# A change to a kernel

A Trainium2 kernel in Tile. Each change is traced through the code before it is run; then its result is given, and at the end why.

## The inputs

From the reference program:

~~~python
D_MODEL = 1024
BATCH = 1
SEQ = 1024
DEPTH = 2
CHUNK = 64
POOL_WINDOWS = (2, 4, 8, 16)
POOL_GROUPS = len(POOL_WINDOWS)
D_POOL = D_MODEL // 2
POOL_GW = D_POOL // POOL_GROUPS
D_CONV = D_MODEL // 2
CONV_WIDTH = 31
D_IN_EVEN = D_POOL + 2 * D_CONV
D_MIX_EVEN = D_POOL + D_CONV
SGU_LEN = 2 * CHUNK
SGU_HEADS = 4
D_SGU = D_MODEL
SGU_HD = D_SGU // SGU_HEADS
D_FF = 2816
FFN_CONV_WIDTH = 3
N_EVEN = (DEPTH + 1) // 2
N_ODD = DEPTH // 2
EPS = 1e-6
kernel_name = "pool_conformer_sgu_convffn_hybrid"
_first_inputs = setup_inputs
~~~

The reference program's inputs, by name, type and shape:

~~~text
x: float32 [1, 1024, 1024]
ev_w_in: float32 [1, 1024, 1536]
ev_pool_w: float32 [1, 4, 128, 128]
ev_pool_scale: float32 [1, 512]
ev_conv_w: float32 [1, 31, 512]
ev_conv_b: float32 [1, 512]
ev_cn_g: float32 [1, 512]
ev_cn_b: float32 [1, 512]
ev_w_out: float32 [1, 1024, 1024]
od_w_in: float32 [1, 1024, 2048]
od_vn_g: float32 [1, 1024]
od_vn_b: float32 [1, 1024]
od_w_s: float32 [1, 4, 128, 128]
od_b_s: float32 [1, 4, 128]
od_w_out: float32 [1, 1024, 1024]
ffn_w_up: float32 [2, 1024, 5632]
ffn_conv_w: float32 [2, 3, 5632]
ffn_conv_b: float32 [2, 5632]
ffn_w_down: float32 [2, 2816, 1024]
mix_norm_g: float32 [2, 1024]
ffn_norm_g: float32 [2, 1024]
final_norm_g: float32 [1024]
~~~

## The kernel

This version passes the check below. Parts that the changes do not touch are left out, as marked.

~~~python
# ... lines 1 to 4 stand in the diff
from concourse import mybir
from concourse._compat import with_exitstack
# ... lines 7 to 12 stand in the diff
P = 128
D = 1024
S = 1024
HS = S // 2
KT = D // P
DP = 512
WINDOWS = (2, 4, 8, 16)
CW = 31
DFF = 2816
NF = DFF // P
NB = 2
# ... lines 24 to 30 left out
NORM_LAG = ((8, 10), (6, 3), (7, 2), (0, 0))
# ... lines 32 to 34 left out
for _name, _w in (
    ("mix_g", 2 * KT),
    ("ffn_g", 2 * KT),
    ("fin_g", KT),
# ... lines 39 to 45 left out
    ("fconv_w", 2 * 3 * 2 * NF),
    ("fconv_b", 2 * 2 * NF),
):
    COLS[_name] = _n
    _n += _w
NCOLS = _n
@with_exitstack
def trunk_kernel(ctx: ExitStack, tc: tile.TileContext, a: dict, out: bass.AP):
    nc = tc.nc
# ... lines 55 to 68 stand in the diff
        return HS if h < 2 else HS // 2
    def half(h):
        lo = h * HS if h < 2 else HS + (h - 2) * HS // 2
        return slice(lo, lo + width(h))
    pend = []
    def later(n, fn):
        pend.append([n, fn])
    def tick(n=1):
        for p in pend:
            p[0] -= n
        while True:
            due = [p for p in pend if p[0] <= 0]
            if not due:
# ... lines 82 to 87 stand in the diff
    nc.vector.memset(ones, 1.0)
    mean_c = const.tile([P, 1], F32, name="mean_c")
    nc.vector.memset(mean_c, 1.0 / DP)
    mhalf = const.tile([P, 4], F32, name="mhalf")
    nc.vector.memset(mhalf, -0.5)
    inv_cnt = const.tile([P, 16], F32, name="inv_cnt")
    for t in range(16):
        nc.gpsimd.memset(inv_cnt[:, t : t + 1], 1.0 / (t + 1))
    table = const.tile([P, 1], F32, name="table")
    nc.scalar.activation(table, ones, AF.Sigmoid)
    g0 = const.tile([P, KT], F32, name="g0")
    nc.scalar.dma_start(g0, cols_d[:, COLS["mix_g"] : COLS["mix_g"] + KT])
    cols = const.tile([P, NCOLS], F32, name="cols")
    def col(name, i):
        c = COLS[name] + i
        return cols[:, c : c + 1]
    def split(src, H, L, leng=None):
# ... lines 105 to 115 stand in the diff
        return load_split(w_d, [P, KT, P], name, leng=leng)
    def mm3(outs, wH, wL, xs, first, last):
        for o, (xH, xL) in zip(outs, xs):
            nc.tensor.matmul(o, wH, xH, start=first, stop=False)
            nc.tensor.matmul(o, wH, xL, start=False, stop=False)
        for o, (xH, xL) in zip(outs, xs):
            nc.tensor.matmul(o, wL, xH, start=False, stop=last)
        tick(sum(o.shape[-1] for o in outs) / HS)
    def gemm_half(o, W, act, h, ks=range(KT)):
        for k in ks:
            mm3([o], W[0][:, k], W[1][:, k], [act[k][h]], k == 0, k == KT - 1)
    def gemm(W, act, name):
        pt = ps2(f"p_{name}")
        for k in range(KT):
            mm3(pt, W[0][:, k], W[1][:, k], act[k], k == 0, k == KT - 1)
        return pt
    def gemm_pair(Ws, act, name):
        pts = [[None, None] for _ in range(2)]
        for h in range(2):
            for i in range(2):
                pts[i][h] = ps(f"p_{name}{i}_{h}")
                gemm_half(pts[i][h], Ws[i], act, h)
        return pts
# ... lines 139 to 167 left out
    class Norm:
        def __init__(self, gname, goff, name, pool=npool, tags=("acc", "sq")):
            self.g, self.off, self.name, self.pool, self.tags = gname, goff, name, pool, tags
            self.acc = [{} for _ in range(4)]
        def feed(self, k, h, eng=nc.vector):
            n = f"{self.name}{k}{h}"
            acc = self.acc[h]
            sq = self.pool.tile([P, width(h)], F32, tag=self.tags[eng in acc], name=f"sq_{n}", bufs=2)
            nc.scalar.activation(sq, x[k][:, half(h)], AF.Square)
            if eng in acc:
                eng.tensor_tensor(acc[eng], acc[eng], sq, op=ALU.add)
            else:
                acc[eng] = sq
        def apply(self, h, fn, d0, d1):
            n = f"{self.name}{h}"
            def stats():
                st = ps(f"st_{n}")
                token_sums(st, list(self.acc[h].values()))
                r = rstd(st, width(h) // P, 1.0 / D, n)
                later(d1, lambda: fn(h, bcast(r, n)))
            later(d0, stats)
        def to(self, act):
            def fn(h, rb):
                for k in range(KT):
                    hf = npool.tile([P, HS], F32, tag="hf", name=f"hf_{self.name}{k}{h}", bufs=3)
                    nc.vector.scalar_tensor_tensor(
                        hf, x[k][:, half(h)], col(self.g, self.off + k), rb, op0=ALU.mult, op1=ALU.mult
                    )
                    H, L = act_half(act, k, h)
                    split(hf, H, L, nc.vector if k % 2 == 0 else nc.gpsimd)
            return fn
# ... lines 199 to 207 stand in the diff
                o = ps(f"po_{name}{h}{m}")
                for i, k in enumerate(order):
# ... lines 210 to 329 stand in the diff
            nc.gpsimd.memset(gl[c][:, :PAD], 0.0)
        y = [[None, None] for _ in range(4)]
        def conv(c, h, acc):
            def src(k):
                o = PAD + h * HS - (CW - 1 - k)
                return gl[c][:, o : o + HS]
            def w(k):
                return col("conv_w", c * CW + k)
            n = f"{c}{h}"
            nc.scalar.activation(acc, src(CW - 1), AF.Identity, bias=col("conv_b", c), scale=w(CW - 1))
            side = None
            for k in range(NSIDE[c]):
                pr = mp.tile([P, HS], F32, tag="pr" if k else "side", name=f"pr{n}_{k}", bufs=2)
                nc.scalar.activation(pr, src(k), AF.Copy, scale=w(k))
                if side is None:
                    side = pr
                else:
                    nc.gpsimd.tensor_tensor(side, side, pr, op=ALU.add)
            for k in range(CW - 2, NSIDE[c] - 1, -1):
                yield nc.vector.scalar_tensor_tensor(acc, src(k), w(k), acc, op0=ALU.mult, op1=ALU.add)
            if h == 0:
                y[c][0] = mp.tile([P, HS], F32, tag="y", name=f"y{c}0", bufs=4)
            else:
                y[c][1] = gl[c][:, PAD + HS :]
            nc.vector.tensor_tensor(y[c][h], acc, side, op=ALU.add)
        def convs(a_, b_, lead=0):
            runs = [conv(*i, ps("pc%d%d" % i)) for i in (a_, b_)]
            for step in range(lead):
                ins = next(runs[0])
            with tc.issue_after(ins.ins) if lead else nullcontext():
                while runs:
                    runs = [r for r in runs if next(r, None) is not None]
        n0 = [Norm("mix_g", 0, "n0"), Norm("mix_g", 0, "n0", mp, ("side", "pr"))]
        h0 = new_act(KT)
        rb = [mp.tile([P, HS], F32, tag="y", name=f"rb{h}", bufs=4) for h in range(2)]
        warm = ps("warm")
        for i in range(WARM):
            nc.tensor.matmul(warm[:, :P], ident, ident, start=True, stop=True)
# ... lines 368 to 375 stand in the diff
                ks = slice(lo, lo + step)
                nc.sync.dma_start(raw[:, ks], src[:, ks])
                last_split = split(raw[:, ks], W[0][:, ks], W[1][:, ks], nc.vector)
                if not h:
                    for k in range(lo, lo + step):
                        nc.sync.dma_start(x[k][:, half(0)], xT[k * P : (k + 1) * P, half(0)])
            if h:
                for k in range(KT):
                    nc.sync.dma_start(x[k][:, half(1)], xT[k * P : (k + 1) * P, half(1)])
        nc.scalar.dma_start(cols, cols_d)
        nc.sync.dma_start(pw, a["pool_w"].rearrange("g c d -> c g d"))
        for h in range(2):
            for k in range(KT):
                xk, g = x[k][:, half(h)], g0[:, k : k + 1]
                H, L = act_half(h0, k, h)
                made = nc.scalar.activation(H, xk, AF.Copy, scale=g)
                nc.vector.scalar_tensor_tensor(L, xk, g, H.bitcast(F32), op0=ALU.mult, op1=ALU.subtract)
        p0 = []
        def have_rb(h, p):
            nc.scalar.copy(rb[h], p)
            if h == 1:
                glu(0, *p0)
        for h in range(2):
            with tc.issue_after((made if h else last_split).ins):
                for k in range(KT):
                    n0[h].feed(k, h, nc.gpsimd if k % 2 and not h else nc.vector)
            n0[h].apply(h, have_rb, N0LAG[h], 3)
        def w_in(f):
            return wtile(a["ev_in"][f], f"win{f}")
        def glu(c, pv, pg):
            for h in range(2):
                g = gl[c][:, PAD + h * HS : PAD + (h + 1) * HS]
                nc.vector.tensor_tensor(g, pg[h], rb[h], op=ALU.mult)
                nc.scalar.activation(g, g, AF.Sigmoid)
                (nc.gpsimd if c else nc.vector).tensor_tensor(g, g, rb[h], op=ALU.mult)
                nc.vector.tensor_tensor(g, pv[h], g, op=ALU.mult)
        def val_gate(c):
            pv, pg = [gemm(w_in(f), h0, f"vg{f}") for f in (4 + c, 8 + c)]
            glu(c, pv, pg)
        ya = [None] * 4
        def pool_group(g, delay):
# ... lines 417 to 423 stand in the diff
                    nc.gpsimd.memset(u[:, :16], 0.0)
                else:
                    nc.vector.tensor_tensor(u[:, :16], pz[0][:, HS - 16 :], rb[0][:, HS - 16 :], op=ALU.mult)
                nc.vector.tensor_tensor(u[:, 16:], pz[h], rb[h], op=ALU.mult)
                s, width = u, 1
                while width < w:
                    t = npool.tile([P, n], F32, tag="acc", name=f"s{g}{h}_{width}")
                    lo = 16 - w + 2 * width
                    nc.gpsimd.tensor_tensor(t[:, lo:], s[:, lo:], s[:, lo - width : n - width], op=ALU.add)
                    s, width = t, 2 * width
                lo = 16
                if h == 0:
                    nc.gpsimd.tensor_tensor(s[:, 16 : 16 + w], s[:, 16 : 16 + w], inv_cnt[:, :w], op=ALU.mult)
                    lo += w
                nc.scalar.activation(s[:, lo:], s[:, lo:], AF.Copy, scale=1.0 / w)
                nc.gpsimd.tensor_tensor(pa[:, half(h)], s[:, 16:], u[:, 16:], op=ALU.subtract)
            def mix():
# ... lines 441 to 447 stand in the diff
                    nc.scalar.activation(H, p, AF.Copy, scale=sc)
                    nc.vector.scalar_tensor_tensor(L, p, sc, H.bitcast(F32), op0=ALU.mult, op1=ALU.subtract)
            later(delay, mix)
        yb = new_act(4)
        def ln(h, d):
            acc = None
            def center():
                nonlocal acc
                mb = ps(f"mb{h}")
                for c in range(4):
                    nc.tensor.matmul(mb, mean_c.broadcast_to([P, P]), y[c][h], start=c == 0, stop=c == 3)
                for c in range(4):
                    nc.vector.tensor_tensor(y[c][h], y[c][h], mb, op=ALU.subtract)
                    if c == 0:
                        acc = npool.tile([P, HS], F32, tag="acc", name=f"lacc{h}")
                        nc.scalar.activation(acc, y[c][h], AF.Square)
                    else:
                        sq = npool.tile([P, HS], F32, tag="sq", name=f"lsq{c}{h}", bufs=2)
                        nc.scalar.activation(sq, y[c][h], AF.Square)
                        nc.vector.tensor_tensor(acc, acc, sq, op=ALU.add)
                later(d[1], var)
            def var():
                st = ps(f"st_ln{h}")
                token_sums(st, [acc])
                r = rstd(st, 4, 1.0 / DP, f"ln{h}")
                later(d[2], lambda: swish(r))
            def swish(r):
                rb = bcast(r, f"ln{h}")
                for c in range(4):
                    yt = y[c][h]
                    b = col("cn_b", c)
                    nc.vector.scalar_tensor_tensor(yt, yt, col("cn_g", c), rb, op0=ALU.mult, op1=ALU.mult)
                    sg = npool.tile([P, HS], F32, tag="hf", name=f"ysg{c}{h}", bufs=3)
                    nc.scalar.activation(sg, yt, AF.Sigmoid, bias=b)
                    nc.vector.scalar_tensor_tensor(yt, yt, b, sg, op0=ALU.add, op1=ALU.mult)
                    H, L = act_half(yb, c, h)
# ... lines 484 to 490 stand in the diff
        def out_ya():
            for m in range(KT):
                if m % 2 == 0:
                    W = wout(m, slice(0, 4), f"evoa{m}")
                pt = ps2(f"poa{m}")
                for k in (3, 2, 1, 0):
                    mm3(pt, W[0][:, m % 2, k], W[1][:, m % 2, k], ya[k], k == 3, k == 0)
                for h in range(2):
                    nc.vector.tensor_tensor(x[m][:, half(h)], pt[h], x[m][:, half(h)], op=ALU.add)
        def out_yb(h):
            for m in range(KT):
                if m % 2 == 0:
                    W = wout(m, slice(4, 8), f"evob{m}{h}")
                o = ps(f"pob{m}{h}")
                for k in range(4):
# ... lines 506 to 512 stand in the diff
        pool_group(3, 40)
        val_gate(2)
        convs((1, 0), (1, 1))
        pool_group(2, 40)
        convs((2, 0), (2, 1))
        pool_group(1, 40)
        pool_group(0, 31)
        val_gate(3)
        convs((3, 0), (3, 1), LEAD)
        tick(1000)
        ln(0, LN0)
        out_ya()
        ln(1, LN1)
        out_yb(0)
# ... lines 527 to 539 stand in the diff
                out=ws, in_=ws, pattern=[[0, 4], [1, P]], compare_op=ALU.is_ge, fill=0.0, base=0,
                channel_multiplier=-1,
            )
            pt = ps("rows")
            nc.tensor.matmul(
                pt, ones.broadcast_to([P, P]), ws.rearrange("p a b -> p (a b)"), start=True, stop=True
            )
            for j in range(KT):
                q = slice(j // 2 * P, (j // 2 + 1) * P)
                nc.vector.scalar_tensor_tensor(
                    bias[:, j], pt[:, q], col("vn_b", j), bs[:, j // 2], op0=ALU.mult, op1=ALU.add
# ... lines 551 to 557 stand in the diff
        Ws = [wtile(a["od_u"][j], f"odu{j}") for j in range(2)]
        for j, pt in enumerate(gemm_pair(Ws, h2, "odu")):
            evict_u(j, pt)
        later(8, spatial_weights)
        for j in range(2, KT):
            evict_u(j, gemm(wtile(a["od_u"][j], f"odu{j}"), h2, f"odu{j}"))
        v = [[None, None] for _ in range(2)]
        def gate_in(h):
            for ch in range(2):
                pts = [ps(f"pv{h}{ch}_{i}") for i in range(4)]
                for k2 in range(4):
                    src = a["od_in"][k2 * 2 * P : (k2 + 1) * 2 * P, D + ch * HS : D + (ch + 1) * HS]
                    H, L = load_split(src.rearrange("(k p) c -> p k c", p=P), [P, 2, HS], f"wv{h}{ch}{k2}")
                    for kk in range(2):
                        k = 2 * k2 + kk
                        aH, aL = h2[k][h]
                        for n in range(4):
                            o = pts[n]
                            tn = slice(n * P, (n + 1) * P)
                            nc.tensor.matmul(o, aH[:, tn], H[:, kk], start=k == 0, stop=False)
# ... lines 578 to 600 left out
        uv = new_act(KT)
        def spatial(h, j):
            pt = ps(f"psv{h}{j}")
            for n in range(4):
                vs = v[h][j // 4][:, n, (j % 4) * P : (j % 4 + 1) * P]
                nc.tensor.matmul(pt[:, n * P : (n + 1) * P], vs, ws[:, j // 2], start=True, stop=True)
            sv = pt.rearrange("p (n q) -> p n q", q=P)
            nc.vector.scalar_tensor_tensor(
                sv, sv, col("vn_g", j), bias[:, j : j + 1].broadcast_to([P, 4, P]), op0=ALU.mult, op1=ALU.add
            )
            ut = u[j][:, half(h)]
            nc.vector.tensor_tensor(ut, pt, ut, op=ALU.mult)
            H, L = act_half(uv, j, h)
            split(ut, H, L, nc.vector if j % 2 == 0 else nc.gpsimd)
        gate_in(0)
        for j in range(KT):
            later(28 + 4 * j, lambda j=j: spatial(0, j))
        gate_in(1)
        tick(1000)
# ... lines 620 to 638 stand in the diff
    k, f = w.shape
    return np.ascontiguousarray(w.reshape(k // P, P, f // P, P).transpose(2, 1, 0, 3))
def _columns(v):
    return np.ascontiguousarray(v).reshape(-1, P).T
def kernel(**inputs):
    import concourse.bacc as bacc
    from concourse.bass_utils import run_bass_kernel_spmd
    i = {k: np.asarray(v) for k, v in inputs.items()}
    conv_w = i["ev_conv_w"][0].reshape(CW, 4, P).transpose(1, 0, 2)
# ... lines 648 to 661 left out
    arrays = {
        "xT": np.ascontiguousarray(i["x"][0].T),
        "cols": np.ascontiguousarray(np.concatenate([_columns(c) for c in cols], axis=1)),
        "ev_in": _tiles(i["ev_w_in"][0]),
        "pool_w": i["ev_pool_w"][0],
        "ev_out": _tiles(i["ev_w_out"][0]),
        "od_in": i["od_w_in"][0],
        "od_u": _tiles(i["od_w_in"][0][:, :D]),
        "wsT": np.ascontiguousarray(i["od_w_s"][0].transpose(2, 0, 1)),
# ... lines 671 to 680 stand in the diff
    }
    out = nc.dram_tensor("outT", (D, S), F32, kind="ExternalOutput").ap()
    with tile.TileContext(nc, schedule_with_timeline_sim=True) as tc:
        with tc.manual_schedule(engines={mybir.EngineType.PE}):
            trunk_kernel(tc, aps, out)
    r = run_bass_kernel_spmd(nc, [{f"in_{k}": v for k, v in arrays.items()}], core_ids=[0])
    return np.ascontiguousarray(r.results[0]["outT"].T)[None]
~~~

## The check

Each version is built for the chip and then run in the instruction-level simulator with its race detector on. The run must end, and the outputs must be finite and agree with the reference within bounds. A version can fail by a data race, a semaphore race, a deadlock, NaN or inf, wrong values, a read of memory that it has not written, or a refusal by the build. The simulator fills memory that was never written with NaN and refuses most reads of bytes that still belong to an earlier tile. Tile gives a tile its slot at its first write; tiles of one tag take their slots in the order in which the code first writes them, while other ready work may be reordered; a deadlock over slots is found when the kernel is built.

## Change 1, to the kernel above

~~~diff
--- before.py
+++ after.py
@@ -1,4 +1,4 @@
-from contextlib import ExitStack, nullcontext
+from contextlib import ExitStack, contextmanager, nullcontext
 import numpy as np
 import concourse.bass as bass
 import concourse.tile as tile
@@ -7,6 +7,7 @@
 from concourse.masks import make_identity
 F32 = mybir.dt.float32
 F32R = mybir.dt.float32r
+BF16 = mybir.dt.bfloat16
 AF = mybir.ActivationFunctionType
 ALU = mybir.AluOpType
 PSUM = bass.MemoryType.PSUM
@@ -55,14 +56,20 @@
     xT, cols_d = a["xT"], a["cols"]
     const = ctx.enter_context(tc.tile_pool(name="const", bufs=1))
     xpool = ctx.enter_context(tc.tile_pool(name="xpool", bufs=1))
-    hpool = ctx.enter_context(tc.tile_pool(name="hpool", bufs=4 * KT))
-    wr = ctx.enter_context(tc.tile_pool(name="wr", bufs=2))
-    wh = ctx.enter_context(tc.tile_pool(name="wh", bufs=4))
+    actp = ctx.enter_context(tc.tile_pool(name="actp", bufs=28))
     npool = ctx.enter_context(tc.tile_pool(name="npool", bufs=2))
     tiny = ctx.enter_context(tc.tile_pool(name="tiny", bufs=2))
-    psum = ctx.enter_context(tc.tile_pool(name="psum", bufs=8, space=PSUM))
+    now = {}
+    @contextmanager
+    def stage(name, psum):
+        with (
+            tc.tile_pool(name=name, bufs=1, reuse_waits="tile") as mp,
+            tc.tile_pool(name=f"ps_{name}", bufs=psum, space=PSUM, reuse_waits="tile") as pp,
+        ):
+            now.update(mp=mp, pp=pp)
+            yield mp
     def ps(name):
-        return psum.tile([P, HS], F32, tag="pp", name=name)
+        return now["pp"].tile([P, HS], F32, tag="pp", name=name)
     def ps2(name):
         return [ps(f"{name}_{h}") for h in range(2)]
     def width(h):
@@ -82,6 +89,8 @@
                 return
             pend.remove(due[0])
             due[0][1]()
+    zero = const.tile([P, HS], BF16, name="zero")
+    nc.vector.memset(zero, 0.0)
     ident = const.tile([P, P], F32, name="ident")
     make_identity(nc, ident)
     ones = const.tile([P, 1], F32, name="ones")
@@ -105,11 +114,12 @@
         made = nc.scalar.copy(H, src)
         (leng or nc.gpsimd).tensor_tensor(L, src, H.bitcast(F32), op=ALU.subtract)
         return made
-    def load_split(src_ap, shape, name, rawpool=wr, hlpool=wh, rtag="wr", htag="wh", nr=2, nh=4, leng=None):
-        raw = rawpool.tile(shape, F32, tag=rtag, name=f"r_{name}", bufs=nr)
+    def load_split(src_ap, shape, name, leng=None):
+        mp = now["mp"]
+        raw = mp.tile(shape, F32, tag="wr", name=f"r_{name}", bufs=2)
         nc.sync.dma_start(raw, src_ap)
-        H = hlpool.tile(shape, F32R, tag=htag, name=f"H_{name}", bufs=nh)
-        L = hlpool.tile(shape, F32R, tag=htag, name=f"L_{name}", bufs=nh)
+        H = mp.tile(shape, F32R, tag="wh", name=f"H_{name}", bufs=4)
+        L = mp.tile(shape, F32R, tag="wh", name=f"L_{name}", bufs=4)
         split(raw, H, L, leng)
         return H, L
     def wtile(w_d, name, leng=None):
@@ -199,9 +209,10 @@
     def new_act(n):
         return [[None, None] for _ in range(n)]
     def act_half(act, k, h):
-        act[k][h] = [hpool.tile([P, HS], F32R, tag="h", name=f"act{i}{k}{h}") for i in "HL"]
+        t = actp.tile([P, 2, HS], F32R, tag="act", name=f"act{k}{h}")
+        act[k][h] = [t[:, i] for i in range(2)]
         return act[k][h]
-    def out_proj(w_d, act, nxt, nact, name, order=range(KT)):
+    def out_proj(w_d, act, nxt, fin, name, order=range(KT)):
         for h in range(2):
             for m in range(KT):
                 W = wtile(w_d[m], f"{name}{m}_{h}")
@@ -210,120 +221,289 @@
                     mm3([o], W[0][:, k], W[1][:, k], [act[k][h]], i == 0, i == KT - 1)
                 nc.vector.tensor_tensor(x[m][:, half(h)], o, x[m][:, half(h)], op=ALU.add)
                 nxt.feed(m, h)
-            nxt.apply(h, nxt.to(nact), *NORM_LAG[h])
-    evicted = []
-    def ffn(layer, act, hid_pool, nxt, fin, parts):
-        with tc.tile_pool(name=f"ffn{layer}", bufs=1) as fp:
-            def wup(j):
-                return [wtile(a["w_up"][layer, part * NF + j], f"u{layer}_{part}_{j}") for part in range(2)]
-            def up(j):
-                z = []
-                if j == 0:
-                    pts = gemm_pair(wup(j), act, f"u{layer}_{j}")
+            nxt.apply(h, fin, *NORM_LAG[h])
+    def new_set():
+        return actp.tile([P, 2, HS], F32R, tag="act", name="set")
+    def put_set(sets, p, src, leng):
+        t = new_set()
+        nc.scalar.copy(t[:, 0], src)
+        leng.tensor_tensor(t[:, 1], src, t[:, 0].bitcast(F32), op=ALU.subtract)
+        sets[p].append((t[:, 0], t[:, 1]))
+    BUFS = {"raw": 4, "S": 2, "hl": 6, "z": 3}
+    def buf(tag, shape, dtype, name):
+        if tag == "m":
+            return npool.tile(shape, dtype, tag="hf", name=name, bufs=3)
+        return now["mp"].tile(shape, dtype, tag=tag, name=name, bufs=BUFS[tag])
+    class Quad:
+        def __init__(self, name, load, nk, sets, evict):
+            self.name, self.nk, self.sets, self.evict = name, nk, sets, evict
+            self.load, self.a, self.sums = load, None, None
+        def operand(self, p):
+            if self.a is None:
+                self.a = self.load()
+            a11, a12, a21, a22 = self.a
+            n = self.name
+            w = [P, self.nk, P]
+            if p == 5:
+                s = buf("S", [P, 2, self.nk * P], F32, f"S_{n}")
+                self.sums = [s[:, i].rearrange("p (k c) -> p k c", c=P) for i in range(2)]
+                s1, s2 = self.sums
+                nc.gpsimd.tensor_tensor(s1, a21, a22, op=ALU.add)
+                nc.gpsimd.tensor_tensor(s2, s1, a11, op=ALU.subtract)
+            if p == 7:
+                s3, s4 = self.sums
+                nc.gpsimd.tensor_tensor(s3, a11, a21, op=ALU.subtract)
+                nc.gpsimd.tensor_tensor(s4, a12, s4, op=ALU.subtract)
+            src = {1: a11, 2: a12, 4: a22}[p] if p in (1, 2, 4) else self.sums[{5: 0, 6: 1, 7: 0, 3: 1}[p]]
+            t = buf("hl", [P, 2, self.nk * P], F32R, f"w{p}_{n}")
+            H, L = [t[:, i].rearrange("p (k c) -> p k c", c=P) for i in range(2)]
+            nc.scalar.copy(H, src)
+            nc.gpsimd.tensor_tensor(L, src, H.bitcast(F32), op=ALU.subtract)
+            return H, L
+        def product(self, p, o, start):
+            H, L = self.operand(p)
+            B = self.sets[p]
+            for k in range(self.nk):
+                xH, xL = B[k]
+                first = start and k == 0
+                nc.tensor.matmul(o, H[:, k], xH, start=first, stop=False, skip_group_check=True)
+                nc.tensor.matmul(o, H[:, k], xL, start=False, stop=False, skip_group_check=True)
+                nc.tensor.matmul(o, L[:, k], xH, start=False, stop=k == self.nk - 1, skip_group_check=True)
+                tick()
+        def step(self, p):
+            n = self.name
+            if p == 1:
+                self.qa = now["pq"].tile([P, HS], F32, tag="qa", name=f"qa_{n}")
+                self.product(1, self.qa, True)
+                self.qb = now["pq"].tile([P, HS], F32, tag="qb", name=f"qb_{n}")
+                if now["primed"] < 2:
+                    now["primed"] += 1
+                    nc.tensor.matmul(self.qb, zero[:, :P], zero, start=True, stop=True)
+                nc.scalar.copy(self.qb, self.qa)
+            elif p == 5:
+                self.qe = now["pq"].tile([P, HS], F32, tag="qe", name=f"qe_{n}")
+                self.product(5, self.qe, True)
+                self.s5 = buf("m", [P, HS], F32, f"s5_{n}")
+                nc.scalar.copy(self.s5, self.qe)
+                self.evict(5, self)
+            elif p == 6:
+                self.product(6, self.qb, False)
+                nc.vector.tensor_tensor(self.qe, self.qb, self.s5, op=ALU.add)
+            elif p == 2:
+                self.product(2, self.qa, False)
+                self.evict(11, self)
+            elif p == 7:
+                self.product(7, self.qb, False)
+                self.evict(22, self)
+            elif p == 3:
+                self.product(3, self.qe, False)
+                self.evict(12, self)
+            else:
+                self.product(4, self.qb, False)
+                self.evict(21, self)
+    def run_quads(quads, half_first):
+        n = len(quads)
+        order, i0 = [(0, 1), (0, 5)], 0
+        if half_first:
+            order = [(0, 1), (0, 2), (1, 1), (1, 2), (0, 5), (1, 5), (0, 6), (1, 6), (0, 7), (1, 7)]
+            order += [(0, 3), (1, 3), (0, 4), (2, 1), (1, 4), (2, 5)]
+            i0 = 2
+        for i in range(i0, n):
+            order += [(i, 6), (i, 2), (i + 1, 1), (i, 7), (i, 3), (i + 1, 5), (i, 4)]
+        for i, p in order:
+            if i < n:
+                yield i, p
+                quads[i].step(p)
+    def first_sets(nxt, sets):
+        def fn(h, rb):
+            def norm(k, o):
+                nc.vector.scalar_tensor_tensor(
+                    o, x[k][:, half(h)], col(nxt.g, nxt.off + k), rb, op0=ALU.mult, op1=ALU.mult
+                )
+            n = f"{nxt.name}"
+            if h == 0:
+                for p, lo in ((1, 0), (2, 4)):
+                    for k in range(lo, lo + 4):
+                        hf = npool.tile([P, HS], F32, tag="hf", name=f"hf_{n}{k}", bufs=3)
+                        norm(k, hf)
+                        put_set(sets, p, hf, nc.vector if k % 2 == 0 else nc.gpsimd)
+                return
+            for k in range(4):
+                b, t, t34 = [buf("z", [P, 2, HS], F32, f"{i}_{n}{k}") for i in ("b", "t", "t34")]
+                norm(k, b[:, 0])
+                H, L = [i.bitcast(F32) for i in sets[1][k]]
+                nc.vector.tensor_tensor(t[:, 0], b[:, 0], H, op=ALU.subtract)
+                nc.vector.tensor_tensor(t[:, 0], t[:, 0], L, op=ALU.subtract)
+                put_set(sets, 5, t[:, 0], nc.gpsimd)
+                norm(k + 4, b[:, 1])
+                nc.vector.tensor_tensor(t[:, 1], b[:, 1], t[:, 0], op=ALU.subtract)
+                put_set(sets, 6, t[:, 1], nc.vector)
+                nc.vector.tensor_tensor(t34[:, 0], b[:, 1], b[:, 0], op=ALU.subtract)
+                put_set(sets, 7, t34[:, 0], nc.vector if k % 2 else nc.gpsimd)
+                put_set(sets, 3, b[:, 1], nc.gpsimd)
+                H, L = [i.bitcast(F32) for i in sets[2][k]]
+                nc.vector.tensor_tensor(t34[:, 1], H, t[:, 1], op=ALU.subtract)
+                nc.vector.tensor_tensor(t34[:, 1], t34[:, 1], L, op=ALU.add)
+                put_set(sets, 4, t34[:, 1], nc.vector)
+        return fn
+    def new_sets():
+        return {p: [] for p in range(1, 8)}
+    NP = NF // 2
+    def turns(cap=3, window=4, build=9.0, mm=4.8):
+        done, made, free, t, last, todo = [0] * 4, [], [0.0] * NP, 0.0, 0.0, []
+        while min(done) < NP:
+            m = len([x for x in todo if x[0] == "turn"]) % 4
+            while len(made) < NP and len(made) < min(done) + window:
+                i = len(made)
+                last = max(last, free[i - window] if i >= window else 0.0) + build
+                made.append(last)
+                todo.append(("build", i))
+            lo = done[m]
+            hi = min(max(sum(a <= t for a in made), lo + 1), lo + cap, len(made))
+            t = max(t, made[hi - 1]) + mm * (hi - lo)
+            todo.append(("turn", m, lo, hi))
+            done[m] = hi
+            for i in range(min(done)):
+                free[i] = free[i] or t
+        return todo
+    def up(layer, sets, hid_d):
+        def load(j):
+            def fn():
+                raws = []
                 for part in range(2):
-                    f = part * NF + j
-                    n = f"u{layer}_{part}_{j}"
-                    if j == 0:
-                        pt = pts[part]
-                    else:
-                        pt = gemm(wtile(a["w_up"][layer, f], n), act, n)
-                    w = [col("fconv_w", (layer * 3 + i) * 2 * NF + f) for i in range(3)]
-                    b = col("fconv_b", layer * 2 * NF + f)
-                    zt = fp.tile([P, S], F32, tag="z", name=f"z_{n}", bufs=3)
+                    r = buf("raw", [P, KT, P], F32, f"r_u{layer}_{part}_{j}")
+                    nc.sync.dma_start(r, a["w_up"][layer, part * NF + j])
+                    raws.append(r)
+                return raws[0][:, :4], raws[0][:, 4:], raws[1][:, :4], raws[1][:, 4:]
+            return fn
+        def evict(j):
+            z, edge = [None, None], [None]
+            def taps(part):
+                f = part * NF + j
+                w = [col("fconv_w", (layer * 3 + i) * 2 * NF + f) for i in range(3)]
+                return w, col("fconv_b", layer * 2 * NF + f)
+            def main(part, h, src):
+                w, b = taps(part)
+                if z[part] is None:
+                    z[part] = buf("z", [P, 2, HS], F32, f"z{part}_{layer}_{j}")
+                o = z[part][:, h]
+                nc.scalar.activation(o, src, AF.Identity, bias=b, scale=w[2])
+                for s in (1, 2):
+                    nc.vector.scalar_tensor_tensor(
+                        o[:, s:], src[:, : HS - s], w[2 - s], o[:, s:], op0=ALU.mult, op1=ALU.add
+                    )
+            def border(part, last):
+                w, _ = taps(part)
+                o = z[part][:, 1]
+                for s in (1, 2):
+                    nc.vector.scalar_tensor_tensor(
+                        o[:, :s], last[:, 2 - s :], w[2 - s], o[:, :s], op0=ALU.mult, op1=ALU.add
+                    )
+            def fn(c, q):
+                if c == 11:
+                    main(0, 0, q.qa)
+                    edge[0] = tiny.tile([P, 2], F32, tag="edge", name=f"edge{layer}_{j}", bufs=3)
+                    nc.scalar.copy(edge[0], q.qa[:, HS - 2 :])
+                elif c == 22:
+                    nc.vector.tensor_tensor(q.s5, q.qb, q.s5, op=ALU.add)
+                    main(1, 1, q.s5)
+                elif c == 12:
+                    main(0, 1, q.qe)
+                    border(0, edge[0])
+                elif c == 21:
+                    main(1, 0, q.qb)
+                    border(1, q.qb[:, HS - 2 :])
                     for h in range(2):
-                        nc.scalar.activation(zt[:, half(h)], pt[h], AF.Identity, bias=b, scale=w[2])
-                    for s in (1, 2):
-                        for h, lo, hi in ((0, 0, HS - s), (0, HS - s, HS), (1, 0, HS - s)):
-                            o = zt[:, h * HS + lo + s : h * HS + hi + s]
-                            nc.vector.scalar_tensor_tensor(
-                                o, pt[h][:, lo:hi], w[2 - s], o, op0=ALU.mult, op1=ALU.add
-                            )
-                    z.append(zt)
-                H = hid_pool.tile([P, S], F32R, tag="hid", name=f"dH{layer}_{j}")
-                L = hid_pool.tile([P, S], F32R, tag="hid", name=f"dL{layer}_{j}")
-                for h in range(2):
-                    cs = half(h)
-                    sg = fp.tile([P, HS], F32, tag="sg", name=f"sg{layer}_{j}{h}")
-                    nc.scalar.activation(sg, z[1][:, cs], AF.Sigmoid)
-                    nc.vector.tensor_tensor(z[1][:, cs], z[1][:, cs], sg, op=ALU.mult)
-                    nc.vector.tensor_tensor(z[0][:, cs], z[0][:, cs], z[1][:, cs], op=ALU.mult)
-                    split(z[0][:, cs], H[:, cs], L[:, cs], nc.vector)
-                return H, L
-            def wdown(b, mg, n, other=False):
-                src = a["w_down"][layer, b * NB * P : (b + 1) * NB * P, mg * HS : (mg + 1) * HS]
-                return load_split(
-                    src.rearrange("(f p) c -> p f c", p=P), [P, NB, HS], n, fp, *((wh, "wrd", "wh") if other else (fp, "wrd", "whd"))
+                        sg = buf("m", [P, HS], F32, f"sg{layer}_{j}{h}")
+                        nc.scalar.activation(sg, z[1][:, h], AF.Sigmoid)
+                        nc.vector.tensor_tensor(z[1][:, h], z[1][:, h], sg, op=ALU.mult)
+                        nc.vector.tensor_tensor(z[0][:, h], z[0][:, h], z[1][:, h], op=ALU.mult)
+                    nc.sync.dma_start(hid_d[j], z[0])
+            return fn
+        quads = [Quad(f"u{layer}_{j}", load(j), 4, sets, evict(j)) for j in range(NF)]
+        for _ in run_quads(quads, True):
+            pass
+    def down(layer, hid_d, nxt):
+        made = {}
+        def build(i):
+            z = []
+            for f in (2 * i, 2 * i + 1):
+                t = buf("z", [P, 2, HS], F32, f"d{layer}_{f}")
+                nc.sync.dma_start(t, hid_d[f])
+                z.append(t)
+            b11, b12, b21, b22 = z[0][:, 0], z[0][:, 1], z[1][:, 0], z[1][:, 1]
+            t12 = buf("z", [P, 2, HS], F32, f"t12d{layer}_{i}")
+            s = new_sets()
+            put_set(s, 1, b11, nc.vector)
+            nc.vector.tensor_tensor(t12[:, 0], b12, b11, op=ALU.subtract)
+            put_set(s, 5, t12[:, 0], nc.vector)
+            nc.vector.tensor_tensor(t12[:, 1], b22, t12[:, 0], op=ALU.subtract)
+            put_set(s, 6, t12[:, 1], nc.vector)
+            put_set(s, 2, b21, nc.vector)
+            nc.vector.tensor_tensor(b12, b22, b12, op=ALU.subtract)
+            put_set(s, 7, b12, nc.vector)
+            put_set(s, 3, b22, nc.vector)
+            nc.vector.tensor_tensor(b21, b21, t12[:, 1], op=ALU.subtract)
+            put_set(s, 4, b21, nc.vector)
+            made[i] = s
+        def load(m, lo, hi):
+            def fn():
+                raws = []
+                for mm in (2 * m, 2 * m + 1):
+                    r = buf("raw", [P, 2 * (hi - lo), P], F32, f"r_d{layer}_{mm}_{lo}")
+                    nc.sync.dma_start(r, a["w_down"][layer, mm, :, 2 * lo : 2 * hi])
+                    raws.append(r.rearrange("p (k two) c -> p two k c", two=2))
+                return raws[0][:, 0], raws[0][:, 1], raws[1][:, 0], raws[1][:, 1]
+            return fn
+        def evict(m, final):
+            def add(mm, h, src, eng=nc.vector):
+                xs = x[mm][:, half(h)]
+                eng.tensor_tensor(xs, src, xs, op=ALU.add)
+            def fn(c, q):
+                if c == 5:
+                    add(2 * m + 1, 1, q.s5, nc.gpsimd)
+                    return
+                mm, h, src = {
+                    11: (2 * m, 0, q.qa), 22: (2 * m + 1, 1, q.qb), 12: (2 * m, 1, q.qe), 21: (2 * m + 1, 0, q.qb)
+                }[c]
+                add(mm, h, src)
+                if final:
+                    nxt.feed(mm, h)
+            return fn
+        todo = turns()
+        quads = []
+        when = {}
+        for what in todo:
+            if what[0] == "build":
+                when.setdefault(len(quads), []).append(what[1])
+            else:
+                _, m, lo, hi = what
+                class Sets:
+                    def __init__(self, lo, hi):
+                        self.lo, self.hi = lo, hi
+                    def __getitem__(self, p):
+                        return [made[i][p][0] for i in range(self.lo, self.hi)]
+                quads.append(
+                    Quad(f"d{layer}_{m}_{lo}", load(m, lo, hi), hi - lo, Sets(lo, hi), evict(m, hi == NP))
                 )
-            def down(b, hid):
-                for mg in range(2):
-                    H, L = wdown(b, mg, f"wd{layer}_{b}_{mg}")
-                    for mi in range(4):
-                        m = mg * 4 + mi
-                        pt = ps2(f"pd{layer}_{b}_{m}")
-                        for f in range(NB):
-                            aH, aL = hid[b * NB + f]
-                            mm3(
-                                pt,
-                                H[:, f, mi * P : (mi + 1) * P],
-                                L[:, f, mi * P : (mi + 1) * P],
-                                [(aH[:, half(t)], aL[:, half(t)]) for t in range(2)],
-                                f == 0,
-                                f == NB - 1,
-                            )
-                        for t in range(2):
-                            nc.vector.tensor_tensor(x[m][:, half(t)], pt[t], x[m][:, half(t)], op=ALU.add)
-            def down_last(bs, hid, parts):
-                fs = [b * NB + f for b in bs for f in range(NB)]
-                kept = {}
-                for h in parts:
-                    for mg in range(2):
-                        if h == 3:
-                            ws = kept[mg]
-                        else:
-                            ws = kept[mg] = [
-                                wdown(b, mg, f"wd{layer}_{b}_{mg}_{h}", (h, mg) == (2, 1)) for b in bs
-                            ]
-                        pts = [ps(f"pdl{layer}_{mg}{i}{h}")[:, : width(h)] for i in range(4)]
-                        def prod(mi, f):
-                            i = fs.index(f)
-                            H, L = ws[i // NB]
-                            aH, aL = hid[f]
-                            cs = slice(mi * P, (mi + 1) * P)
-                            mm3(
-                                [pts[mi]], H[:, i % NB, cs], L[:, i % NB, cs],
-                                [(aH[:, half(h)], aL[:, half(h)])], i == 0, i == len(fs) - 1,
-                            )
-                        def evict(mi):
-                            m = mg * 4 + mi
-                            evicted.append(
-                                nc.vector.tensor_tensor(
-                                    x[m][:, half(h)], pts[mi], x[m][:, half(h)], op=ALU.add
-                                )
-                            )
-                            nxt.feed(m, h)
-                        late = 1 if (h, mg) == (0, 0) else NB
-                        for f in fs[: NB]:
-                            for mi in range(4):
-                                prod(mi, f)
-                        for f in fs[NB : -late]:
-                            for mi in range(4):
-                                prod(mi, f)
-                        for mi in range(4):
-                            for f in fs[-late:]:
-                                prod(mi, f)
-                            evict(mi)
-                    nxt.apply(h, fin, *NORM_LAG[h + (len(parts) > 2 and h == 0)])
-            hid, done = [], 0
-            nb = NF // NB
-            for j in range(NF):
-                hid.append(up(j))
-                if j >= NB and (j - NB) % NB == 0 and done < nb - 2:
-                    down(done, hid)
-                    done += 1
-            down_last((nb - 2, nb - 1), hid, parts)
-    poolA = tc.tile_pool(name="poolA1", bufs=8)
-    hidp = poolA.__enter__()
-    with tc.tile_pool(name="mix0", bufs=1) as mp:
+        for i, p in run_quads(quads, False):
+            if p == 1:
+                for b in when.get(i, ()):
+                    build(b)
+    def ffn(layer, sets, nxt, fin):
+        hid_d = [tc.dram_tile([P, 2, HS], F32, name=f"hid{layer}_{j}") for j in range(NF)]
+        with (
+            stage(f"ffn{layer}", 2) as fp,
+            tc.tile_pool(name=f"pq{layer}", bufs=2, space=PSUM, reuse_waits="tile") as pq,
+        ):
+            now.update(pq=pq, primed=0)
+            tick(1000)
+            up(layer, sets, hid_d)
+            down(layer, hid_d, nxt)
+            for h in range(2):
+                nxt.apply(h, fin, 0, 0)
+            tick(1000)
+    with stage("mix0", 8) as mp:
         pw = mp.tile([P, 4, P], F32, name="pw")
         gl = [mp.tile([P, PAD + S], F32, name=f"gl{c}") for c in range(4)]
         for c in range(4):
@@ -368,8 +548,8 @@
         first = []
         for h in range(2):
             src = a["ev_in"][4 + 4 * h]
-            raw = wr.tile([P, KT, P], F32, tag="wr", name=f"r_first{h}")
-            W = [wh.tile([P, KT, P], F32R, tag="wh", name=f"{i}_first{h}") for i in "HL"]
+            raw = mp.tile([P, KT, P], F32, tag="wr", name=f"r_first{h}", bufs=2)
+            W = [mp.tile([P, KT, P], F32R, tag="wh", name=f"{i}_first{h}", bufs=4) for i in "HL"]
             first.append(W)
             step = 4 if h else 2
             for lo in range(0, KT, step):
@@ -417,7 +597,7 @@
             w = WINDOWS[g]
             n = HS + 16
             pz = gemm(w_in(g), h0, f"za{g}")
-            pa = hidp.tile([P, S], F32, tag="hid", name=f"pa{g}")
+            pa = actp.tile([P, S], F32, tag="act", name=f"pa{g}")
             for h in range(2):
                 u = npool.tile([P, n], F32, tag="hf", name=f"u{g}{h}", bufs=3)
                 if h == 0:
@@ -441,7 +621,7 @@
                 pt = ps2(f"ppool{g}")
                 for h in range(2):
                     nc.tensor.matmul(pt[h], pw[:, g], pa[:, half(h)], start=True, stop=True)
-                H, L = [hidp.tile([P, S], F32R, tag="hid", name=f"ya{i}{g}") for i in "HL"]
+                H, L = [actp.tile([P, S], F32R, tag="act", name=f"ya{i}{g}") for i in "HL"]
                 sc = col("pool_scale", g)
                 ya[g] = [(H[:, half(h)], L[:, half(h)]) for h in range(2)]
                 for p, (H, L) in zip(pt, ya[g]):
@@ -484,7 +664,8 @@
                     split(yt, H, L, nc.vector if c % 2 == 0 else nc.gpsimd)
             later(d[0], center)
         n1 = Norm("ffn_g", 0, "n1")
-        h1 = new_act(KT)
+        h1 = new_sets()
+        to_h1 = first_sets(n1, h1)
         def wout(m, ks, name):
             src = a["ev_out"][m : m + 2, :, ks].rearrange("m p k c -> p m k c")
             return load_split(src, [P, 2, 4, P], name)
@@ -506,7 +687,7 @@
                     mm3([o], W[0][:, m % 2, k], W[1][:, m % 2, k], [yb[k][h]], k == 0, k == 3)
                 nc.vector.tensor_tensor(x[m][:, half(h)], o, x[m][:, half(h)], op=ALU.add)
                 n1.feed(m, h)
-            n1.apply(h, n1.to(h1), *NORM_LAG[h])
+            n1.apply(h, to_h1, *NORM_LAG[h])
         p0 += gemm_pair(first, h0, "vg0")
         val_gate(1)
         convs((0, 0), (0, 1))
@@ -527,13 +708,12 @@
         out_yb(1)
     n2 = Norm("mix_g", KT, "n2")
     h2 = new_act(KT)
-    ffn(0, h1, hidp, n2, n2.to(h2), (0, 1))
-    poolA.__exit__(None, None, None)
-    with tc.tile_pool(name="mix1", bufs=1) as mp:
+    ffn(0, h1, n2, n2.to(h2))
+    with stage("mix1", 8) as mp:
         bias = mp.tile([P, KT, P], F32, name="bias")
         ws = mp.tile([P, 4, P], F32, name="ws")
         def spatial_weights():
-            bs = wr.tile([P, 4, P], F32, tag="wr", name="bs")
+            bs = mp.tile([P, 4, P], F32, tag="wr", name="bs", bufs=2)
             nc.sync.dma_start(ws, a["wsT"])
             nc.sync.dma_start(bs, a["b_s"].partition_broadcast(P))
             nc.gpsimd.affine_select(
@@ -551,7 +731,7 @@
                 )
         u = []
         def evict_u(j, pt):
-            ut = mp.tile([P, S], F32, tag="u", name=f"ut{j}", bufs=KT)
+            ut = actp.tile([P, S], F32, tag="act", name=f"ut{j}")
             for h in range(2):
                 nc.scalar.activation(ut[:, half(h)], pt[h], AF.Gelu)
             u.append(ut)
@@ -620,19 +800,17 @@
         for j in range(KT):
             later(28 + 4 * j, lambda j=j: spatial(1, j))
         n3 = Norm("ffn_g", KT, "n3")
-        h3 = new_act(KT)
-        out_proj(a["od_out"], uv, n3, h3, "odo")
+        h3 = new_sets()
+        out_proj(a["od_out"], uv, n3, first_sets(n3, h3), "odo")
     n4 = Norm("fin_g", 0, "n4")
     def final(h, rb):
         def store(k):
             xk = x[k][:, half(h)]
-            with tc.issue_after(evicted[-1].ins):
-                nc.vector.scalar_tensor_tensor(xk, xk, col("fin_g", k), rb, op0=ALU.mult, op1=ALU.mult)
+            nc.vector.scalar_tensor_tensor(xk, xk, col("fin_g", k), rb, op0=ALU.mult, op1=ALU.mult)
             nc.sync.dma_start(out[k * P : (k + 1) * P, half(h)], xk)
         for k in range(KT):
-            later(0 if h == 3 else k, lambda k=k: store(k))
-    with tc.tile_pool(name="poolA3", bufs=8) as hidp:
-        ffn(1, h3, hidp, n4, final, (0, 2, 3))
+            later(0, lambda k=k: store(k))
+    ffn(1, h3, n4, final)
     while pend:
         tick(1)
 def _tiles(w):
@@ -671,10 +849,10 @@
         "b_s": i["od_b_s"][0],
         "od_out": _tiles(i["od_w_out"][0]),
         "w_up": np.stack([_tiles(w) for w in i["ffn_w_up"]]),
-        "w_down": i["ffn_w_down"],
+        "w_down": np.stack([_tiles(w) for w in i["ffn_w_down"]]),
     }
     arrays = {k: np.ascontiguousarray(v) for k, v in arrays.items()}
-    nc = bacc.Bacc("TRN2", target_bir_lowering=False, num_devices=1)
+    nc = bacc.Bacc("TRN2", target_bir_lowering=False, num_devices=1, dynamic_dma_scratch_size=1024)
     aps = {
         k: nc.dram_tensor(f"in_{k}", v.shape, mybir.dt.from_np(v.dtype), kind="ExternalInput").ap()
         for k, v in arrays.items()
~~~

### Trace

1. Hunks in order.
- Imports, `BF16`.
- Pools: `hpool`, `wr`, `wh`, `psum` go; `actp` (tag "act", 28 slots) and `stage` (SBUF pool `mp`, PSUM pool "pp") come.
- `zero` [P,512] bf16, memset on VectorE.
- `load_split` draws "wr" (2) and "wh" (4) from `now["mp"]`.
- `act_half`: H and L share one [P,2,512] tile.
- `out_proj` takes `fin`; new `put_set`, `buf`, `Quad`, `run_quads`, `first_sets`, `turns`, `up`, `down`, `ffn`; PSUM tags qa, qb, qe (2 each); DRAM tiles `hid_d`.
- mix0/mix1: `first`, `pa`, `ya`, `ut`, `bs` change pools; `h1`, `h3` become sets.
- `final` loses `issue_after`; `w_down` tiled; DMA scratch 1024.

2. Algebra. With s1=a21+a22, s2=s1-a11, s3=a11-a21, s4=a12-s2 (sums[1] holds s2 when p=7 overwrites it), and t1=b12-b11, t2=b22-t1, set 7=b22-b12, set 4=b21-t2: qa=P1+P2=C11; qb=P1+P6; qe=qb+P5+P3=C12; qb+P7+P5=C22; qb+P7+P4=C21. Test with a22=1, b21=1, all else 0: s1=s2=1, t1=t2=0, P1=P6=P7=0, P4=1, C21=1, correct. In `down`, C22 arrives as `add(2m+1,1,q.s5)` plus `q.qb` after p=7. `b12` and `b21` are overwritten only after their last uses as sources. Index 2k+two of `w_down` matches hid tiles 2i, 2i+1.

3. Written-bits of qb. Does `product(6, self.qb, False)` overwrite the ScalarE copy of P1? The Trainium skill, PSUM page, states that ScalarE and VectorE writes leave the bits alone, and that a matmul without the first flag adds only where the bit is set. `now["primed"] < 2` puts a zero matmul of 128x512 into the first two qb tiles. In `up`'s order the second qb (1,1) is written while the first is still needed at (0,6), so they take both slots. No later `start=True` targets qb, so the bits stay set. For qe, `product(5, self.qe, True)` sets all 512 columns before VectorE writes P1+P6+P5, and product 3 adds. PSUM: 2 "pp" + 3x2 = 8 banks.

4. When is `sets[1]` filled? `n1.apply(h, to_h1, *NORM_LAG[h])` defers h=0 by 8 then 10 ticks, h=1 by 6 then 3. `out_yb(1)` ticks 8x4=32, so fn(0) runs in mix0; stats(1) stays pending. `ffn` calls `tick(1000)`: stats(1) runs and queues fn(1) with 3. Each `tick()` in product (0,1) counts one; at k=2 fn(1) is traced, before (0,5) reads `sets[5]`. Its "z" buffers come from the ffn `mp`. Layer 1 follows the same path through `out_proj` (64 ticks per half).

5. "act" count in `up`. Sets 1 and 2 give 8 tiles, fn(1) gives 5x4=20: exactly 28, all read until quad 21. Other act tiles (`yb`, `ya`, `h0`) have their last readers in mix0. fn(1) per k: b, t, t34 use the 3 "z" slots; b(k+1) waits until one of them is released, and the readers of each depend on no later z tile. In mix1: h2 16 + `ut` 8 = 24; `uv` half 0 needs 8 more, and h2[.][0] free after `gate_in(0)`, traced before `spatial(0, j)`.

6. "z" in `up`, 3 slots, first writes in code order: (0,2) z0_0, (1,2) z0_1, (0,7) z1_0, (1,7) z1_1. fn(1) is traced before all of these. The fourth, z1_1, is first written at (1,7) by `nc.scalar.activation(o, src, AF.Identity, ...)`. A slot frees only when z0_0, z0_1 or z1_0 is released. z0_0 and z1_0 are released by evict 21 of quad 0 at (0,4): the gating and `nc.sync.dma_start(hid_d[j], z[0])`. z0_1 is released at (1,4), which needs z1_1. Does (0,4) depend on the z1_1 write?

7. TensorE side. The PE order is manual: (1,7), (0,3), (1,3), (0,4). Product (1,7) needs operand w7 of quad 1; (1,3) adds into qe_1; (0,4) adds into qb_0 after evict 22 of quad 0 read it. None needs z1_1. "hl" has 6 slots, each released by its own product, so w4_0 gets one. "S": S_0 and S_1 fill both slots, S_2 comes at (2,5) after w3_0 releases S_0. "raw": quads 0 and 1 hold 4; quad 2 waits for w4_0's split of a22. No TensorE cycle there.

8. The "m" tag, which is npool "hf", bufs=3. Evict 21 of quad 0 needs `sg = buf("m", ...)`. Code order of first writes: s5_0 (0,5), s5_1 (1,5), then sg00, sg01 at (0,4). s5_0 is released after `main(1, 1, q.s5)` at (0,7), which has z1_0. s5_1 is held by the blocked `main(1,1)` of quad 1. That leaves two slots for sg00 and sg01; sg comes after both s5 in order, so no tag-order block arises. Evict 21 also runs `main(1, 0, q.qb)` into the existing z1_0, and evict 12 at (0,3) writes z0_0[:,1], existing. Other ready ScalarE and VectorE work may be reordered past the blocked write. So quad 0 finishes, z1_0 frees, z1_1 is written. The suspicion of step 6 closes.

9. Steady `up`, i=2: (1,4) frees z0_1, z1_1; (2,2) z0_2, (2,7) z1_2, (3,2) z0_3 after (2,4). qa_2 at (2,1) needs qa_0, released at (0,2). At most 3 z live.

10. `down`, `turns()`. Start: builds 0..3 (window 4), all in `when[0]`, traced at (0,1) before its step. 4x7=28 act tiles, available once `up` releases its sets; each build uses 3 z and frees them. made=9,18,27,36. Turns: m0 0:1 (t=13.8), m1 0:1 (18.6), m2 0:2 (28.2), m3 0:3 (42.6). Then min(done)=1, build 4 goes to `when[4]`, traced at (4,1). Order for i=3: (3,6), (3,2), (4,1), (3,7), (3,3), (4,5), (3,4). Build 4's act writes need set 0's slots, read by quad 3 at k=0. Sets 1, 5, 6, 2 of build 0 are free after (3,2); 7, 3, 4 after later products. Quad 4 is m0 with lo=1; sum(a<=42.6)=4, hi=min(4,4,5)=4, so it reads builds 1..3 only. Products (3,7), (3,3), (3,4) need no part of build 4.

11. Could a quad read a just-traced build at (i,1) or (i,5) before (i-1,4)? A new build whose predecessor slots belong to quad i-1: puts 1 and 5 come first and need two slots; (i-1,1), (i-1,5), (i-1,6), (i-1,2) have freed four. (i,6) follows (i-1,4). No cycle.

12. Last turns and operands. Each m gets one turn with hi==11; `nxt.feed` fires once per (mm,h), with C22 after the GpSimd add. GpSimd touches only SBUF (`q.s5`, x, raws). `nc.vector.tensor_tensor(self.qe, self.qb, self.s5)` has one PSUM input. `nc.scalar.copy(self.qb, self.qa)` is a 4-byte PSUM write. After `tick(1000)`, `later(0, ...)` items drain in the same loop, so `ps` uses the ffn pool.

13. Space: act 112 KiB, x 32 KiB; ffn raw 16, S 8, hl 24, z 12 = 60 KiB; npool about 14. Sum 218 KiB plus const (zero 1 KiB, ident 0.5, cols under 2.5) against 223 with the 1 KiB scratch. In bytes: 114688+32768+61440+npool (acc 2x2112, sq 2x2048, hf 3x2112 = 14656)=223552; limit about 228,200; about 4,600 remain. cols: 40+176+176... fconv 264+88=352, conv_w 124, gains 40, others near 32: about 548x4=2192; zero 1024, ident 512, small tiles and `tiny` a few hundred. Total about 4200. The `rstd`/`bcast` tiles and mix0 tags are partly left out. mix0: pw 2, gl about 17, pr 4, side 4, y 8, wr 8, wh 16 = 59 KiB, just under the ffn stage.

14. Weighing. No certain fault follows. Possible ones, by first met: SBUF space with a margin of some hundred bytes (build), slot cycles on z/act (closed in 8, 10, 11), precision of the Strassen sums. The riskiest new access is accumulation onto the ScalarE copy in qb, closed by the `now["primed"] < 2` matmul. The forecast is a pass.

Verdict before the run: it passes the check (chance of passing: 52 in 100).

### Result

The version passed the check. It also gave the right result on a Trainium2 chip.

## Why change 1 passed

A near version deadlocked:

~~~text
DeadlockException: Deadlock detected!
Tile r_u0_1_1_2475 (needed by I-2476, InstDMACopy from kernel.py::377) is waiting for a slot of tag 'raw' of pool 'ffn0' (bufs=3); all of that tag's slots are held by r_u0_0_0_2320, r_u0_0_1_2473, r_u0_1_0_2322.
If the tiles on a line above must be live at the same time, raise bufs= for their tag or give some of them another tag.
  line 863, in kernel: with tile.TileContext(nc, schedule_with_timeline_sim=True) as tc:
~~~

From that version to this one:

~~~diff
--- before.py
+++ after.py
@@ -230,5 +230,5 @@
         leng.tensor_tensor(t[:, 1], src, t[:, 0].bitcast(F32), op=ALU.subtract)
         sets[p].append((t[:, 0], t[:, 1]))
-    BUFS = {"raw": 3, "S": 2, "hl": 6, "z": 4}
+    BUFS = {"raw": 4, "S": 2, "hl": 6, "z": 3}
     def buf(tag, shape, dtype, name):
         if tag == "m":
@@ -238,5 +238,5 @@
         def __init__(self, name, load, nk, sets, evict):
             self.name, self.nk, self.sets, self.evict = name, nk, sets, evict
-            self.load, self.a, self.sums = load, None, {}
+            self.load, self.a, self.sums = load, None, None
         def operand(self, p):
             if self.a is None:
@@ -245,17 +245,15 @@
             n = self.name
             w = [P, self.nk, P]
-            if p in (5, 6) and 1 not in self.sums:
-                s = buf("S", [P, 2, self.nk * P], F32, f"S12_{n}")
-                s1, s2 = [s[:, i].rearrange("p (k c) -> p k c", c=P) for i in range(2)]
+            if p == 5:
+                s = buf("S", [P, 2, self.nk * P], F32, f"S_{n}")
+                self.sums = [s[:, i].rearrange("p (k c) -> p k c", c=P) for i in range(2)]
+                s1, s2 = self.sums
                 nc.gpsimd.tensor_tensor(s1, a21, a22, op=ALU.add)
                 nc.gpsimd.tensor_tensor(s2, s1, a11, op=ALU.subtract)
-                self.sums[1], self.sums[2] = s1, s2
-            if p in (7, 3) and 3 not in self.sums:
-                s = buf("S", [P, 2, self.nk * P], F32, f"S34_{n}")
-                s3, s4 = [s[:, i].rearrange("p (k c) -> p k c", c=P) for i in range(2)]
+            if p == 7:
+                s3, s4 = self.sums
                 nc.gpsimd.tensor_tensor(s3, a11, a21, op=ALU.subtract)
-                nc.gpsimd.tensor_tensor(s4, a12, self.sums[2], op=ALU.subtract)
-                self.sums[3], self.sums[4] = s3, s4
-            src = {1: a11, 2: a12, 4: a22}[p] if p in (1, 2, 4) else self.sums[{5: 1, 6: 2, 7: 3, 3: 4}[p]]
+                nc.gpsimd.tensor_tensor(s4, a12, s4, op=ALU.subtract)
+            src = {1: a11, 2: a12, 4: a22}[p] if p in (1, 2, 4) else self.sums[{5: 0, 6: 1, 7: 0, 3: 1}[p]]
             t = buf("hl", [P, 2, self.nk * P], F32R, f"w{p}_{n}")
             H, L = [t[:, i].rearrange("p (k c) -> p k c", c=P) for i in range(2)]
~~~

The tightest place is the "raw" tag in the `half_first` order of `up`. Each `load(j)` makes two raw tiles, and `operand` calls it at a quad's first step. The order begins (0,1), (0,2), (1,1), so quad 1 loads both its tiles before (0,5) is traced: four raw tiles. `BUFS` with `"raw": 4` holds them. The rule comes from the code and the message: tiles of one tag that must be live together need that many slots.

The near version had `"raw": 3`. The message shows r_u0_1_1_2475 waiting behind r_u0_0_0_2320, r_u0_0_1_2473 and r_u0_1_0_2322. A slot could come only from quad 0, since r_u0_0_1_2473, the other tile of quad 1 (the names give part, then quad), is last read in sums that also need r_u0_1_1_2475. The message names no further link. Likely: quad 0 releases its first tile after the sums at p=7, which there wanted a third "S" tile (`S34_`) behind `S12_` of both quads with `"S": 2`. `S12_` of quad 0 is read by those same sums, and `S12_` of quad 1 is computed from the waiting tile. The passing code overwrites one `S_` tile in place, so each quad holds one slot. `"raw": 3` with the in-place sums was not run; `"raw": 4` with two S tiles was not run either.

The trace in hindsight. Step 7 decided it: quads 0 and 1 hold four raw tiles and one S tile each. One phrase there is false: "quad 2 waits for w4_0's split of a22". Neither of its loads has to: r_u0_0_0 holds a11 and a12 of quad 0, last read by the sums at (0,7), and r_u0_0_1 holds those of quad 1, last read by the sums at (1,7); both are traced before (0,4). Step 13 rested on left-out lines and guessed sizes (`cols`, `tiny`, `rstd`, mix0 tags); step 4 rested on the left-out `rstd` and `bcast`, step 5 partly on left-out `gate_in` lines. The build settles the SBUF margin and the slot cycles on "z", "act" and "hf"; the check settles the precision of the sums. The chip run supports the qb priming for that run.

To carry over. When a change interleaves the steps of two work items that draw on shared pool tags, count for each tag the tiles first written before the earliest one can be released, and follow that release through the other tags it needs. Check that `bufs` covers the count, less any tile whose write that release does not depend on.
